# A change to a kernel

A Trainium2 kernel in raw Bass. Each change is traced through the code before it is run; then its result is given, and at the end why.

## The inputs

From the reference program:

~~~python
D_MODEL = 2048
BATCH = 1
SEQ = 256
DEPTH = 1
GRID_W = 64
CTX_LEN = 256
EPS = 1e-6
MLA_HEADS = 8
MLA_NOPE = 128
MLA_ROPE = 64
MLA_V = 128
MLA_Q_RANK = 512
MLA_KV_RANK = 512
MLA_SCALE = (MLA_NOPE + MLA_ROPE) ** -0.5
ROPE_BASE = 10000.0
NA_HEADS = 4
NA_HEAD_DIM = 128
NA_KH = 8
NA_KW = 16
NA_SCALE = NA_HEAD_DIM ** -0.5
FN_GROUPS = 4
FN_CH = 128
MLA_WIDTH = MLA_HEADS * MLA_V
NA_WIDTH = NA_HEADS * NA_HEAD_DIM
FN_WIDTH = FN_GROUPS * FN_CH
MIX_WIDTH = MLA_WIDTH + NA_WIDTH + FN_WIDTH
IN_SPLITS = (MLA_Q_RANK, MLA_KV_RANK, MLA_ROPE, NA_WIDTH, NA_WIDTH, NA_WIDTH, FN_WIDTH)
IN_COLS = sum(IN_SPLITS)
D_FF = 5632
CONV_W = 3
Q_BLOCK = 128
HEAD_DIM = 64
A_Q_HEADS = 16
A_KV_HEADS = 4
A_GROUP = A_Q_HEADS // A_KV_HEADS
WINDOW = 128
B_HEADS = 16
BLOCK = 128
D_FF_2 = ((8 * D_MODEL // 3 + 255) // 256) * 256
A_Q_W = A_Q_HEADS * HEAD_DIM
A_KV_W = A_KV_HEADS * HEAD_DIM
B_W = B_HEADS * HEAD_DIM
IN_WIDTH = sum(IN_SPLITS_2)
_drawn_inputs = setup_inputs
def setup_inputs(seed=0):
    out = dict(first_inputs(seed))
    for name, value in second_inputs(seed + 1).items():
        if name != "x":
            out[name + "_2"] = value
    return out
def setup_inputs(seed=0):
    import zlib
    import numpy as np
    out = dict(_drawn_inputs(seed))
    spreads = {}
    factors = {'g_attn': 7.577,
     'g_ffn': 3.292,
     'g_q': 8.0,
     'g_kv': 8.0,
     'na_rpb': 8.0,
     'conv_b': 4.058,
     'norm_mix_g_2': 5.144,
     'sink_logits_2': 17.777,
     'norm_ffn_g_2': 4.065,
     'norm_final_g_2': 7.653}
    for name, (base, spread) in spreads.items():
        noise = np.random.default_rng([zlib.crc32(name.encode()), seed]).standard_normal(out[name].shape)
        drawn = base * np.exp(spread * noise) if base else spread * noise
        out[name] = __import__('jax').numpy.asarray(drawn.astype(out[name].dtype))
    for name, factor in factors.items():
        out[name] = (out[name] * factor).astype(out[name].dtype)
    return out
~~~

## The kernel

This version passes the check below. Parts that the changes do not touch are left out, as marked.

~~~python
from contextlib import ExitStack
import numpy as np
import concourse.bass as bass
from concourse import mybir
F32 = mybir.dt.float32
F32R = mybir.dt.float32r
ALU = mybir.AluOpType
ACT = mybir.ActivationFunctionType
AX_X = mybir.AxisListType.X
P = 128
D = 2048
T = 256
KT = D // P
FF = 5632
FT = FF // P
R = 4
RR = 6
LEAD = R
LAG = 2
CH = 1024
GW = 512
CPG = KT // 2
EPS = 1e-6
BIG = 1e30
MLA_H, NOPE, ROPE, VD, RANK = 8, 128, 64, 128, 512
RT = RANK // P
MLA_SCALE = (NOPE + ROPE) ** -0.5
NA_H, NA_ROWS, GRID_W, NA_KH, NA_KW = 4, 4, 64, 8, 16
NA_SCALE = 128 ** -0.5
FN_G = 4
HEADS = MLA_H + NA_H
A_H, A_KV, B_H, HD = 16, 4, 16, 64
PAIRS = A_H // 2
# ... lines 34 to 38 left out
for _name, _n in (("b_first", 4 * KT), ("b_late", 4 * KT), ("g_attn", KT), ("g_ffn", KT),
                  ("g_q", RT), ("g_kv", RT), ("conv_w", 3 * 2 * FT), ("conv_b", 2 * FT),
                  ("g_final", KT), ("g_mix2", KT), ("g_ffn2", KT), ("g_final2", KT),
                  ("sink", 2 * A_H), ("eps", 1)):
# ... lines 43 to 53 left out
for _s, _n in (("kn", CPG), ("vn", CPG), ("uqn", 4), ("uqr", 2), ("ukn", 4), ("ukv", 4), ("f", CPG), ("qn", CPG),
               ("out", 4 * CPG), ("up", 22 * CPG), ("down", 2 * FT),
               ("qa", 2 * CPG), ("kva", CPG), ("qkb", 4 * CPG), ("vb", 2 * CPG), ("gates", 8 * CPG),
               ("bra", 16), ("brb", 16), ("out2", 4 * CPG), ("up2", 22 * CPG), ("down2", 2 * FT)):
# ... lines 58 to 60 left out
BASE = {s: AT[(s, 0)] for s in dict.fromkeys(q[0] for q in CHUNKS)}
# ... lines 62 to 65 left out
for _s, _per in (("kn", 2), ("vn", 2), ("ukn", 2), ("ukv", 2), ("qn", 2), ("f", 2)):
# ... lines 67 to 85 left out
FIRST_EXTRA = {}
_n = 0
for _c in range(N_CHUNKS):
    FIRST_EXTRA[_c] = _n
# ... lines 90 to 101 stand in the diff
O2_AT = {7: (0, 1), 8: (2,), 9: (3, 4, 5, 6, 7)}
ROWS = {}
N_ROWS = 0
for _s, _n in (("kva", 2), ("vb", 4)):
    ROWS[_s] = N_ROWS
    N_ROWS += _n
NORM = {}
_t = 0
for _i, (_s, _n) in enumerate((("ffn", KT), ("fin", KT), ("mix2", KT), ("ffn2", KT), ("fin2", KT))):
# ... lines 111 to 119 left out
    for half, where in enumerate((pos // GRID_W, pos % GRID_W)):
# ... lines 121 to 152 left out
def two_blocks(nc, stream, cvec_d, c_bc_d, vecs_d, xc_d, x_d, rpb, w_fnet, base_tab, rope_tab, dft_tab, na_mask,
               stick_tab, dist_tab, outT):
    ctx = ExitStack()
    with ctx:
        def sem(name):
            return ctx.enter_context(nc.semaphore(name))
# ... lines 159 to 168 left out
        hi, _ = place("hi", [P, R, CH], F32R)
        lo, _ = place("lo", [P, R, CH], F32R)
        x, home = place("x", [P, KT, T])
        tmp, tmp_at = place("tmp", [P, 4, T])
        base, _ = place("base", [P, 2 * P + 2])
        ident, ones, pick = base[:, 0:P], base[:, P:2 * P], base[0:4, 2 * P:2 * P + 2]
# ... lines 175 to 191 left out
        pair, both_at = place("pair", [P, KT, 2, T], F32R)
        reg = top[0]
        assert reg + 96 * K1 <= nc.sbuf_usable_end, reg + 96 * K1 - nc.sbuf_usable_end
        both, _ = place("both", [P, KT, 2, 2, T], F32R, both_at)
# ... lines 196 to 200 left out
        qn, _ = place("qn", [P, NA_H, T], at=reg + 48 * K1)
# ... lines 202 to 207 left out
        qnope, _ = place("qnope", [P, MLA_H, T], at=home)
# ... lines 209 to 216 left out
        of_raw, _ = place("of_raw", [P, FN_G, T], at=reg + 88 * K1)
        hid, _ = place("hid", [P, FT, 2, T], F32R, reg)
        sq_acc, _ = place("sq_acc", [P, 2, 2, T], at=reg + 88 * K1)
        sq_slot, _ = place("sq_slot", [P, 2, 2, T], at=reg + 92 * K1)
        gate, _ = place("gate", [P, 4, T], at=reg + 88 * K1)
        val, _ = place("val", [P, 4, T], at=reg + 92 * K1)
        qa, _ = place("qa", [P, PAIRS, T], at=reg)
        ka, _ = place("ka", [P, 2, T], at=reg + 8 * K1)
        va, _ = place("va", [P, 2, A_KV * HD], at=reg + 10 * K1)
        qkb, _ = place("qkb", [P, 2 * PAIRS, T], at=reg + 12 * K1)
# ... lines 227 to 237 left out
        ps = ctx.enter_context(nc.psum_tensor("ps", [P, 8, 512], F32))
# ... lines 239 to 241 left out
        def half(bank, i):
            return ps[:, bank, i * T:(i + 1) * T]
# ... lines 244 to 254 left out
        hi_ready, lo_ready, weights_used, extra_used = sem("hi_ready"), sem("lo_ready"), sem("weights_used"), sem("extra_used")
# ... lines 256 to 271 left out
        flipped, flips_copied, mixed = sem("flipped"), sem("flips_copied"), sem("mixed")
        bias_masked = sem("bias_masked")
        fn_copied = sem("fn_copied")
        o_raw, om_hi, om_lo, on_hi, on_lo, of_hi, of_lo = (sem("o_raw"), sem("om_hi"), sem("om_lo"), sem("on_hi"),
                                                           sem("on_lo"), sem("of_hi"), sem("of_lo"))
        uv_done, uv_copied, spec_done, spec_copied, fn_done = (sem("uv_done"), sem("uv_copied"), sem("spec_done"),
                                                              sem("spec_copied"), sem("fn_done"))
        sums_ready, rows_copied, resid = sem("sums_ready"), sem("rows_copied"), sem("resid")
        sq_piece, sq_added, sq_sum, mix_ms, x_between = (sem("sq_piece"), sem("sq_added"), sem("sq_sum"), sem("mix_ms"),
# ... lines 281 to 288 left out
        sw_scores, sw_biased, sw_max, sw_neg = sem("sw_scores"), sem("sw_biased"), sem("sw_max"), sem("sw_neg")
        sw_exps, sw_sum, sw_probs, sw_flip, sw_flipc = (sem("sw_exps"), sem("sw_sum"), sem("sw_probs"),
                                                       sem("sw_flip"), sem("sw_flipc"))
        sb_z, sb_zb, sb_ln, sb_sp, sb_suffix, sb_d, sb_a = (sem("sb_z"), sem("sb_zb"), sem("sb_ln"), sem("sb_sp"),
# ... lines 293 to 298 stand in the diff
        def split_view(part, c, k, n):
            return part[:, c % R, 0:k * n].rearrange("p (k n) -> p k n", k=k)
        def split_hi(e, a, b):
            for c in range(a, min(b, N_CHUNKS)):
                p = POS[("weights", c)]
                e.wait_ge(landed[p % RR], 16 * (p // RR + 1))
                if c >= R:
                    e.wait_ge(weights_used, c - R + 1)
                if CHUNKS[c][0] == "kr":
                    src = raw_of(p)[:, 0:CH // 2].rearrange("p (k n) -> p k n", n=ROPE)
                    dst = hi[:, c % R, :].rearrange("p (k j n) -> p k j n", j=2, n=ROPE)
                    e.activation(dst[:, :, 0], src, ACT.Copy)
                    e.activation(dst[:, :, 1], src, ACT.Copy).then_inc(hi_ready, 1)
                else:
                    e.activation(hi[:, c % R, :], raw_of(p), ACT.Copy).then_inc(hi_ready, 1)
        def split_lo(e, a, b):
            for c in range(a, min(b, N_CHUNKS)):
                p = POS[("weights", c)]
                e.wait_ge(hi_ready, c + 1)
                if CHUNKS[c][0] == "kr":
                    src = raw_of(p)[:, 0:CH // 2].rearrange("p (k n) -> p k n", n=ROPE)
                    dst = lo[:, c % R, :].rearrange("p (k j n) -> p k j n", j=2, n=ROPE)
                    top_ = hi[:, c % R, :].rearrange("p (k j n) -> p k j n", j=2, n=ROPE)
                    e.tensor_tensor(dst[:, :, 0], src, top_[:, :, 0].bitcast(F32), ALU.subtract)
                    e.tensor_tensor(dst[:, :, 1], src, top_[:, :, 1].bitcast(F32), ALU.subtract).then_inc(lo_ready, 1)
                else:
                    e.tensor_tensor(lo[:, c % R, :], raw_of(p), hi[:, c % R, :].bitcast(F32), ALU.subtract)\
                        .then_inc(lo_ready, 1)
                for i in range(FIRST_EXTRA[c], FIRST_EXTRA[c] + EXTRA.get(c, 0)):
                    late_dot(e, i)
# ... lines 329 to 344 left out
        def group(e, c0, n_chunks, kpc, w, jobs, need=None):
            for ch in range(n_chunks):
                c = c0 + ch
                e.wait_ge(lo_ready, c + 1)
                for k in range(kpc):
                    kt = ch * kpc + k
                    if need is not None:
                        need(kt)
                    last = jobs(kt, split_view(hi, c, kpc, w)[:, k], split_view(lo, c, kpc, w)[:, k],
                                kt == 0, kt == n_chunks * kpc - 1)
                last.then_inc(weights_used, 1)
        def features(e, bank, whi, wlo, act, first, last):
            out = ps[:, bank, :]
            both_ = act.rearrange("p s t -> p (s t)")
            if first:
                e.matmul(out, whi, both_, start=True, stop=False)
                return e.matmul(out[:, T:2 * T], wlo, act[:, 0, :], start=False, stop=False)
            e.matmul(out[:, T:2 * T], wlo, act[:, 0, :], start=False, stop=False)
            return e.matmul(out, whi, both_, start=False, stop=last)
        def three(e, out, whi, wlo, ahi, alo, first, last):
            e.matmul(out, whi, ahi, start=first, stop=False, skip_group_check=True)
            e.matmul(out, whi, alo, start=False, stop=False, skip_group_check=True)
            return e.matmul(out, wlo, ahi, start=False, stop=last, skip_group_check=True)
# ... lines 368 to 371 left out
        def tok(tt):
            return slice(tt * P, (tt + 1) * P)
        @block.sync
        def _(e):
            e.dma_start(cvec[:], cvec_d).then_inc(s_c, 16)
            e.dma_start(base[:], base_tab).then_inc(s_base, 16)
            def load(p):
                if p >= RR:
                    kind, i = SEQ[p - RR]
                    if kind == "weights":
                        e.wait_ge(lo_ready, i + 1)
# ... lines 383 to 398 left out
                load(p)
            ov = outT.rearrange("(t p) n -> p t n", p=P)
            for i in range(4):
                e.wait_ge(scaled, NORM["fin2"][0] + 4 * (i + 1))
# ... lines 403 to 409 stand in the diff
                e.wait_ge(sq_added, n - 1)
            if scale is None:
                e.activation(sq_slot[:, n % 2], src, ACT.Square).then_inc(sq_piece, 1)
            else:
                e.activation(sq_slot[:, n % 2, 0], src[:, 0], ACT.Square, scale=scale[:, 0:1])
                e.activation(sq_slot[:, n % 2, 1], src[:, 1], ACT.Square, scale=scale[:, 1:2]).then_inc(sq_piece, 1)
        def add_square(e, n, acc, first, apart=1):
            e.wait_ge(sq_piece, n + 1)
            if first:
                e.tensor_copy(acc, sq_slot[:, n % 2]).then_inc(sq_added, 1)
            else:
                e.wait_ge(sq_added, n + 1 - apart)
                e.tensor_tensor(acc, acc, sq_slot[:, n % 2], ALU.add).then_inc(sq_added, 1)
        def sum_squares(e, n, acc, bank):
            e.wait_ge(sq_added, n)
            for k in range(2):
                m = e.matmul(ps[:, bank, 0:T], ones, acc[:, k, :], start=(k == 0), stop=(k == 1))
            m.then_inc(sq_sum, 1)
        def root(e, name):
            idx, n = NORM[name][2], NORM[name][3]
            e.wait_ge(sq_sum, N_SUM[name])
# ... lines 431 to 439 left out
        def norm_scale(e, name, t, src, g, slot=0, out=None):
            if out is None:
                out = tmp[:, t % 4, :]
            e.scalar_tensor_tensor(out=out, in0=src, scalar=g, in1=rinv[:, slot, :], op0=ALU.mult, op1=ALU.mult)\
                .then_inc(scaled, 1)
        PAIRED = {}
        _n = 0
        for _s in ("ffn", "mix2", "ffn2"):
            PAIRED[_s] = _n
# ... lines 449 to 456 stand in the diff
                if t:
                    next_split(e, name, t - 1, split_hi)
                e.wait_ge(scaled, NORM[name][0] + t + 1)
                b = 0.0 if shift is None else shift(t)
                e.activation(pair[:, t, 0, :], tmp[:, t % 4, :], ACT.Copy if shift is None else ACT.Identity, bias=b)\
                    .then_inc(norm_hi, 1)
            next_split(e, name, KT - 1, split_hi)
        def norm_lo_part(e, name, t, shift=None):
            e.wait_ge(norm_hi, PAIRED[name] + t + 1)
            h = pair[:, t, 0, :].bitcast(F32)
            if shift is None:
                e.tensor_tensor(pair[:, t, 1, :], tmp[:, t % 4, :], h, ALU.subtract).then_inc(norm_lo, 1)
            else:
                e.scalar_tensor_tensor(out=pair[:, t, 1, :], in0=tmp[:, t % 4, :], scalar=shift(t), in1=h,
                                       op0=ALU.add, op1=ALU.subtract).then_inc(norm_lo, 1)
# ... lines 472 to 480 left out
        GT1, SH2, SC2, GT2 = (KT * i for i in range(4))
        def shift2(t):
            return late[:, SH2 + t:SH2 + t + 1]
        RES = {"out": 0, "down": 16, "out2": 32, "down2": 48}
        @block.gpsimd
        def _(e):
# ... lines 487 to 496 left out
            e.tensor_tensor(sq_acc[:, 0], sq_slot[:, 0], sq_slot[:, 1], ALU.add).then_inc(c_added, 1)
            for m in range(1, RT):
                e.wait_ge(c_sq, 2 + m + 1)
                e.wait_ge(c_added, m)
                e.tensor_tensor(sq_acc[:, 1], sq_acc[:, 1], sq_slot[:, (m - 1) % 2], ALU.add).then_inc(c_added, 1)
        @block.scalar
        def _(e):
# ... lines 504 to 506 left out
            e.activation(csplit[:, :, 0:2], csil[:], ACT.Copy).then_inc(csplit_hi, 1)
# ... lines 508 to 532 left out
            for kt in range(KT):
                to = mod_end(kt) + 4
# ... lines 535 to 545 left out
            to = BASE["kn"] + 2
# ... lines 547 to 569 left out
            e.activation(tmp[:, 0, :], half(6, 0), ACT.Copy).then_inc(kr_copied, 1)
            e.activation(kre[0:64, 1, :], ps[0:64, 6, T:2 * T], ACT.Copy).then_inc(kr_copied, 1)
            e.activation(kro[64:P, 1, :], ps[64:P, 6, T:2 * T], ACT.Copy).then_inc(kr_copied, 1)
            at = upto(at, "kn", CPG - 1)
            e.wait_ge(weights_used, BASE["kn"] + CPG)
            for m in range(4):
                e.activation(kn[:, m], by_two(ps[:, (7, 0, 1, 2)[m], :]), ACT.Copy).then_inc(kn_copied, 1)
            at = upto(at, "vn", 5)
            e.wait_ge(c_stat, 1)
            e.activation(std[:], half(7, 0), ACT.Sqrt, bias=vec("eps"), scale=1.0 / RANK).then_inc(c_std, 1)
# ... lines 580 to 586 left out
            e.wait_ge(weights_used, BASE["vn"] + CPG)
            for tt in range(4):
                e.activation(vn[:, tt, :], ps[:, 3 + tt, :], ACT.Copy).then_inc(vn_copied, 1)
# ... lines 590 to 595 left out
            for gg in range(2):
                e.wait_ge(weights_used, BASE["ukv"] + 2 * (gg + 1))
# ... lines 598 to 609 left out
            N = 2 * HEADS
            for n in range(N + 2):
                h, t = n // 2, n % 2
                if n == 2 * CPG:
                    e.wait_ge(weights_used, BASE["qn"] + CPG)
                    e.activation(qn[:, 0:2, :], by_two(ps[:, 1, :]), ACT.Copy).then_inc(qn_copied, 1)
                    e.activation(qn[:, 2:4, :], by_two(ps[:, 2, :]), ACT.Copy).then_inc(qn_copied, 1)
                if n < N:
                    e.wait_ge(negmax, n + 1)
                    if n >= 4:
                        e.wait_ge(flipped, n - 3)
                    src = ps[:, 3 + n % 3, :] if h < MLA_H else prob[:, h % 2, t, :]
# ... lines 622 to 637 stand in the diff
                    if n == CPG:
                        e.wait_ge(weights_used, BASE["f"] + CPG)
                        for tt in range(2):
                            e.activation(f_sb[:, tt, :], ps[:, 1 + tt, :], ACT.Copy).then_inc(f_copied, 1)
                    at = upto(at, "qn", n - CPG + 1)
                elif n in OUT_STEP:
                    at = upto(at, "out", OUT_STEP[n] + 1)
                if n in (9, 10, 11, 12):
                    e.wait_ge(uv_done, n - 8)
                    e.activation(uv[:, n - 9, :], ps[:, 7, :], ACT.Copy).then_inc(uv_copied, 1)
# ... lines 648 to 651 left out
                if n == 21:
                    e.wait_ge(om_lo, 4)
                    e.dma_start(x[:], x_d).then_inc(x_again, 16)
                if 1 <= n <= N:
# ... lines 656 to 658 left out
                    if hh >= 2:
                        e.wait_ge(mixed, hh - 1)
                    e.activation(probT[:, hh % 2, :, (i % 2) * P:(i % 2 + 1) * P],
                                 ps[:, 6, :].rearrange("p (k q) -> p k q", k=4), ACT.Copy).then_inc(flips_copied, 1)
                if n >= 3 and n % 2:
                    hh = (n - 3) // 2
                    e.wait_ge(mixed, hh + 1)
                    if hh < MLA_H:
# ... lines 667 to 672 stand in the diff
                e.preload_act_table_set("sqrt_and_others")
                for g in range(4):
                    to = min(b + (g + 1) * size + LEAD + CPG, end - 1)
                    split_hi(e, at, to)
                    at = max(at, to)
                    squares_of(g)
                split_hi(e, end - 1, end)
            def resid_squares(stage, n):
                def squares_of(g):
                    for i in range(2):
                        e.wait_ge(resid, RES[stage] + 4 * g + 2 * i + 2)
                        square(e, n + 2 * g + i, x[:, 4 * g + 2 * i:4 * g + 2 * i + 2, :])
                return squares_of
            def resid_squares_twice(g):
                for i in range(2):
                    e.wait_ge(resid, RES["down"] + 4 * g + 2 * i + 2)
# ... lines 689 to 695 stand in the diff
            def ffn(s_up, s_down, n_ffn, conv):
                def turn(j):
                    b = BASE[s_up] + TURN * j
                    u = SUMS[s_up] + 8 * j
                    def centre_tap(group_, buf, m):
                        f = FT * group_ + m + 4 * j
                        e.activation(buf[:, m, :], tmp[:, m, :], ACT.Identity, bias=vec("conv_b", f),
                                     scale=vec("conv_w", 2 * FT + f)).then_inc(centre, 1)
                    def hidden(m):
                        e.wait_ge(prod, 44 * n_ffn + m + 1 + 4 * j)
                        e.activation(hid[:, 4 * j + m, 0, :], val[:, m, :], ACT.Copy).then_inc(hid_hi, 1)
                    for m in range(4):
                        c = b + LEAD + CPG + 2 * m
                        split_hi(e, c, c + 2)
                        e.wait_ge(sums_ready, u + m + 1)
                        if conv:
                            centre_tap(0, gate, m)
                        else:
                            e.activation(gate[:, m, :], tmp[:, m, :], ACT.Silu).then_inc(silu_done, 1)
                    for m in range(4):
                        c = b + LEAD + 2 * CPG + 2 * m
                        split_hi(e, c, c + 2)
                        if conv:
                            e.wait_ge(sides, 2 * m + 2 + 16 * j)
                            e.activation(gate[:, m, :], gate[:, m, :], ACT.Silu).then_inc(silu_done, 1)
                            e.wait_ge(sums_ready, u + 4 + m + 1)
# ... lines 722 to 734 left out
            e.wait_ge(sq_added, SQ["ffn2"])
            e.dma_start(dist[:], dist_tab).then_inc(s_dist, 16)
            for g in range(2):
                for m in range(4):
                    e.wait_ge(sums_ready, SUMS["qa"] + 4 * g + m + 1)
                    e.activation(qa[:, 4 * g + m, :], tmp[:, m, :], ACT.Copy, scale=HD ** -0.5).then_inc(tmp_read, 1)
# ... lines 741 to 745 left out
            e.wait_ge(weights_used, BASE["kva"] + CPG)
# ... lines 747 to 837 left out
        def _(e):
# ... lines 839 to 873 left out
            to = BASE["kn"] + 2
# ... lines 875 to 880 left out
            for m in range(RT):
                e.wait_ge(ckv_hi, m + 1)
                e.scalar_tensor_tensor(out=ckvn[:, m, 1, :], in0=ps[:, 2 + m, :], scalar=vec("g_kv", m),
                                       in1=ckvn[:, m, 0, :].bitcast(F32), op0=ALU.mult, op1=ALU.subtract).then_inc(ckv_lo, 1)
# ... lines 885 to 891 left out
            e.tensor_tensor(tmp[:, 1, :], tmp[:, 0, :], cos, ALU.mult).then_inc(kr_mul, 1)
            e.wait_ge(kr_turned, 1)
            e.tensor_tensor(tmp[:, 2, :], half(2, 0), sin, ALU.mult).then_inc(kr_mul, 1)
            e.wait_ge(kr_mul, 2)
            e.tensor_tensor(kre[0:64, 0, :], tmp[0:64, 1, :], tmp[0:64, 2, :], ALU.add).then_inc(kr_roped, 1)
            e.tensor_tensor(kro[64:P, 0, :], tmp[64:P, 1, :], tmp[64:P, 2, :], ALU.add).then_inc(kr_roped, 1)
# ... lines 898 to 905 left out
            for g in range(6):
                if g < 4:
                    e.wait_ge(weights_used, BASE["uqn"] + g + 1)
                    dst = qnope[:, 2 * g:2 * g + 2, :]
                else:
                    e.wait_ge(weights_used, BASE["uqr"] + 2)
# ... lines 912 to 917 left out
            for g in range(4):
                e.wait_ge(weights_used, BASE["ukn"] + g + 1)
# ... lines 920 to 923 left out
                if g == 1:
                    for b in range(2):
                        e.wait_ge(q_turned, 2 * b + 2)
                        q = qrope[:, 2 * b:2 * b + 2, :]
                        e.tensor_tensor(tmp[:, 2 * b:2 * b + 2, :], by_two(ps[:, 3 + b, :]),
                                        sin.unsqueeze(1).to_broadcast([P, 2, T]), ALU.mult).then_inc(q_sin, 1)
                        e.tensor_tensor(q, q, cos.unsqueeze(1).to_broadcast([P, 2, T]), ALU.mult).then_inc(q_cos, 1)
                        e.wait_ge(q_sin, b + 1)
                        e.wait_ge(q_cos, b + 1)
                        e.tensor_tensor(q, q, tmp[:, 2 * b:2 * b + 2, :], ALU.add).then_inc(q_roped, 1)
# ... lines 934 to 941 stand in the diff
                    if h >= MLA_H:
                        if n == 2 * MLA_H:
                            e.wait_ge(bias_masked, NA_H)
                        e.wait_ge(flipped, n - 3)
                        pb = prob[:, h % 2, t, :]
                        e.scalar_tensor_tensor(out=pb[:, 0:T], in0=bk[:, 0:T], scalar=NA_SCALE,
                                               in1=bias[:, h - MLA_H, t, :], op0=ALU.mult, op1=ALU.add)\
                            .then_inc(biased, 1)
                        e.tensor_scalar(pb[:, T:2 * T], bk[:, T:2 * T], NA_SCALE, None, ALU.mult).then_inc(biased, 1)
                        e.wait_ge(biased, 2 * (n - 2 * MLA_H + 1))
# ... lines 952 to 955 left out
                    e.tensor_scalar(small[:, 24 + n:25 + n], small[:, n:n + 1],
                                    -(MLA_SCALE if h < MLA_H else 1.0), None, ALU.mult).then_inc(negmax, 1)
# ... lines 958 to 969 left out
                if n < N:
                    e.wait_ge(exps, n + 1)
                    e.reciprocal(small[:, 72 + n:73 + n], small[:, 48 + n:49 + n]).then_inc(recips, 1)
                    e.wait_ge(recips, n + 1)
                    pb = prob[:, h % 2, t, :]
                    e.tensor_scalar(pb, pb, small[:, 72 + n:73 + n], None, ALU.mult).then_inc(probs, 1)
# ... lines 976 to 986 stand in the diff
                    e.tensor_tensor(pair[:, HEADS + c:HEADS + c + 2, 1, :], of_raw[:, c:c + 2, :],
                                    pair[:, HEADS + c:HEADS + c + 2, 0, :].bitcast(F32), ALU.subtract).then_inc(of_lo, 1)
                if n >= 2 * MLA_H + 3 and n % 2:
                    hh = (n - 3) // 2
                    e.wait_ge(on_hi, hh - MLA_H + 1)
                    e.tensor_tensor(pair[:, hh, 1, :], half(0, hh % 2), pair[:, hh, 0, :].bitcast(F32), ALU.subtract)\
                        .then_inc(on_lo, 1)
            late_bias(e, "gt1")
            def sum_out(bank, out):
                e.tensor_reduce(out, ps[:, bank, :].rearrange("p (s t) -> p t s", s=2), AX_X, ALU.add)\
                    .then_inc(sums_ready, 1)
            def add_onto_x(t, src, gt):
                g = 1.0 if gt is None else late[:, gt + t:gt + t + 1]
                e.scalar_tensor_tensor(out=x[:, t, :], in0=src, scalar=g, in1=x[:, t, :], op0=ALU.mult, op1=ALU.add)\
                    .then_inc(resid, 1)
            def residual(stage, n, t, m, gt):
                e.wait_ge(sums_ready, SUMS[stage] + n + 1)
                add_onto_x(t, tmp[:, m, :], gt)
# ... lines 1005 to 1009 left out
            def onto_x(at, stage, size, gt, end, squared_):
                b = BASE[stage]
                for g in range(4):
                    to = min(b + (g + 1) * size + LEAD, end - 1)
                    split_lo(e, at, to)
                    at = max(at, to)
                    e.wait_ge(weights_used, b + (g + 1) * size)
                    for m in range(4):
                        if g:
                            e.wait_ge(resid, RES[stage] + 4 * (g - 1) + m + 1)
                        sum_out(4 * (g % 2) + m, tmp[:, m, :])
                        if m:
                            residual(stage, 4 * g + m - 1, 4 * g + m - 1, m - 1, gt)
                        split_lo(e, at, min(at + 2, end - 1))
                        at = min(at + 2, end - 1)
# ... lines 1025 to 1051 stand in the diff
                    e.scalar_tensor_tensor(out=ffn_gain[:], in0=late[:, SC2:SC2 + KT], scalar=1.0,
# ... lines 1053 to 1059 stand in the diff
                def turn(j):
                    b = BASE[s_up] + TURN * j
                    u = SUMS[s_up] + 8 * j
                    def taps(group_, buf, m):
                        f = FT * group_ + m + 4 * j
                        e.wait_ge(centre, 4 * group_ + m + 1 + 8 * j)
                        e.scalar_tensor_tensor(out=buf[:, m, 1:T], in0=tmp[:, m, 0:T - 1], scalar=vec("conv_w", f),
# ... lines 1067 to 1071 left out
                    def product(m):
# ... lines 1073 to 1076 left out
                        else:
                            e.wait_ge(sums_ready, u + 4 + m + 1)
# ... lines 1079 to 1085 left out
                    e.wait_ge(weights_used, b + CPG)
# ... lines 1087 to 1095 left out
                    e.wait_ge(weights_used, b + 2 * CPG)
# ... lines 1097 to 1122 left out
            e.scalar_tensor_tensor(out=rinv[:, 1, :], in0=ps[:, STAT["mix2"], 0:T], scalar=1.0 / D, in1=rinv[:, 1, :],
                                   op0=ALU.mult, op1=ALU.mult).then_inc(mix_ms, 1)
# ... lines 1125 to 1268 left out
        def _(e):
# ... lines 1270 to 1297 left out
            def first(kt):
# ... lines 1299 to 1301 left out
                whi, wlo = hi[:, c % R], lo[:, c % R]
# ... lines 1303 to 1461 left out
            def mix(h):
# ... lines 1463 to 1467 left out
                else:
                    e.wait_ge(on_lo, h - MLA_H)
# ... lines 1470 to 1472 left out
                m.then_inc(mixed, 1)
            def qn_chunk(i):
                c = BASE["qn"] + i
                e.wait_ge(lo_ready, c + 1)
# ... lines 1477 to 1482 left out
                r.then_inc(weights_used, 1)
            def f_chunk(i):
                c = BASE["f"] + i
                e.wait_ge(lo_ready, c + 1)
# ... lines 1487 to 1493 left out
                r.then_inc(weights_used, 1)
# ... lines 1495 to 1505 left out
            def fourier_channels(a):
# ... lines 1507 to 1510 left out
                for i in range(2):
                    for s in range(2):
                        m = e.matmul(half(7, i), dft_c[:, s * P:(s + 1) * P], uv[:, 2 * a + i, s * T:(s + 1) * T],
                                     start=(s == 0), stop=(s == 1))
                m.then_inc(spec_done, 1)
            def fourier_weights(a):
                if a == 0:
                    e.wait_ge(spec_copied, 2)
                else:
                    e.wait_ge(fn_copied, 1)
# ... lines 1521 to 1530 stand in the diff
                    elif kt < HEADS:
                        e.wait_ge(on_lo, kt - MLA_H + 1)
                    else:
                        e.wait_ge(of_lo, (kt - HEADS) // 2 + 1)
                    for m in range(4):
# ... lines 1536 to 1542 stand in the diff
                    fourier_weights(1)
                if n < N:
                    score(n)
                if n < CPG:
# ... lines 1547 to 1549 left out
                elif n in OUT_STEP:
                    out_chunk(OUT_STEP[n])
                if n in (9, 10, 11, 12):
                    fourier_tokens(n - 9)
                if n in (13, 14):
                    fourier_channels(n - 13)
                if n == 15:
# ... lines 1557 to 1565 stand in the diff
                        r = features(e, banks[m], whi[:, m * P:(m + 1) * P], wlo[:, m * P:(m + 1) * P], act(kt), first_, last)
                    return r
                return jobs
            def px(kt):
                return pair[:, kt]
            def po(kt):
                return pair[:, 2 * OUT_K[kt // 2] + kt % 2]
            def normed(name):
                return lambda kt: e.wait_ge(norm_lo, PAIRED[name] + kt + 1)
            e.wait_ge(exps, N)
            e.wait_ge(flips_copied, N)
            group(e, BASE["out"] + CPG, CPG, 2, GW, wide((3, 4, 5, 6), po))
# ... lines 1578 to 1592 stand in the diff
                    for g in range(2):
                        e.wait_ge(sums_ready, SUMS[s_up] - 4 + 4 * g + 8 * j)
                        group(e, BASE[s_up] + (2 * j + g) * CPG, CPG, 2, GW, wide(range(4 * g, 4 * g + 4), px),
                              need=normed(name) if j == 0 and g == 0 else None)
                def hidden(kt):
                    e.wait_ge(hid_lo, 44 * n_ffn + kt + 1)
                for g in range(4):
                    e.wait_ge(sums_ready, SUMS[s_down] - 4 + 4 * g)
                    b = 4 * (g % 2)
                    group(e, BASE[s_down] + g * FT // 2, FT // 2, 2, GW, wide(range(b, b + 4), lambda kt: hid[:, kt]),
# ... lines 1603 to 1610 stand in the diff
            e.wait_ge(sums_ready, SUMS["qa"] + 4)
            def kva_jobs(kt, whi, wlo, first_, last):
                for m in range(2):
                    features(e, m, whi[:, m * P:(m + 1) * P], wlo[:, m * P:(m + 1) * P], px(kt), first_, last)
                for tt in range(2):
                    r = tokens(e, ps[:, 2 + tt, 0:T], whi[:, T:2 * T], wlo[:, T:2 * T], px(kt)[:, 0, tok(tt)],
                               px(kt)[:, 1, tok(tt)], first_, last)
                return r
            group(e, BASE["kva"], CPG, 2, GW, kva_jobs)
            e.wait_ge(sums_ready, SUMS["qa"] + 8)
            for g in range(4):
                if g == 1:
                    e.wait_ge(rows_copied, ROWS["kva"] + 2)
                e.wait_ge(sums_ready, SUMS["qkb"] - 4 + 4 * g)
                b = 4 - 4 * (g % 2)
                group(e, BASE["qkb"] + g * CPG, CPG, 2, GW, wide(range(b, b + 4), px))
            e.wait_ge(sums_ready, SUMS["qkb"] + 12)
# ... lines 1628 to 1634 left out
            e.wait_ge(sums_ready, SUMS["qkb"] + 16)
# ... lines 1636 to 1639 left out
            def bra_chunk(c):
                jobs = wide((0, 1, 2, 3), px)
                e.wait_ge(lo_ready, BASE["bra"] + c + 1)
                e.wait_ge(o2_lo, c + 1)
                for k in range(2):
                    kt = 2 * c + k
                    last = jobs(kt, split_view(hi, BASE["bra"] + c, 2, GW)[:, k],
                                split_view(lo, BASE["bra"] + c, 2, GW)[:, k], kt == 0, kt == PAIRS - 1)
                last.then_inc(weights_used, 1)
            def gate_chunks(g, a, b):
# ... lines 1650 to 1653 left out
                for ch in range(a, b):
                    c = BASE["gates"] + g * CPG + ch
                    e.wait_ge(lo_ready, c + 1)
                    for k in range(2):
                        kt = 2 * ch + k
                        whi, wlo = split_view(hi, c, 2, GW)[:, k], split_view(lo, c, 2, GW)[:, k]
                        for m in range(4):
# ... lines 1661 to 1666 left out
                            last = e.matmul(out, wlo[:, w], pair[:, kt, 0, :], start=False, stop=(kt == KT - 1),
# ... lines 1668 to 1767 left out
            for br, stage in enumerate(("bra", "brb")):
                for g in range(0 if br else 1, 4):
                    if br or g >= 2:
                        e.wait_ge(sums_ready, SUMS[stage] + 4 * (g - 1))
# ... lines 1772 to 1775 left out
                    group(e, BASE[stage] + 4 * g, 4, 2, GW, wide(range(b, b + 4), lambda kt: pair[:, 8 * br + kt]),
                          need=split_mix)
            e.wait_ge(sums_ready, SUMS["brb"] + 12)
            for g in range(4):
                e.wait_ge(sums_ready, SUMS["out2"] - 4 + 4 * g)
# ... lines 1781 to 1789 stand in the diff
    wide = np.zeros(rpb.shape[:2] + (2 * GRID_W - 1,), rpb.dtype)
    o = GRID_W - NA_KW
    wide[:, :, o:o + 2 * NA_KW - 1] = rpb
    return np.stack([wide[:, :, GRID_W - 1 - w:2 * GRID_W - 1 - w] for w in range(GRID_W)])
def lay_stream(g):
# ... lines 1795 to 1805 left out
    qa = w_in2[:, 0:A_H * HD].reshape(D, 2, 2, 4, HD).transpose(0, 1, 3, 2, 4).reshape(D, A_H * HD)
# ... lines 1807 to 1894 left out
~~~

## The check

Each version is built for the chip and then run in the instruction-level simulator with its race detector on. The run must end, and the outputs must be finite and agree with the reference within bounds. A version can fail by a data race, a semaphore race, a deadlock, NaN or inf, wrong values, a read of memory that it has not written, or a refusal by the build. The simulator fills memory that was never written with NaN and refuses most reads of bytes that still belong to an earlier tile. The race detector takes semaphore waits and drains, with what follows from them, as order. Queue order serves between TensorE's matmuls and transposes, except in the row-tile case below; on another engine it does not order a compute instruction's write after an earlier compute instruction's read, whatever the distance. It also counts as data races, when nothing orders them, two engines on one PSUM bank and 32-partition quadrant, reads included; two matmuls from different row tiles of one tiling mode into one bank and quadrant; and two Pool instructions in which different Q7 cores both read or both write the same 16 partitions, the cores being counted from each operand's start partition. A wait on an engine's compute instruction covers its earlier compute instructions. Most reads of SBUF or PSUM bytes last written under another tensor's name are refused, padding included.

## Change 1, to the kernel above

~~~diff
--- before.py
+++ after.py
@@ -90,12 +90,13 @@
     _n += EXTRA.get(_c, 0)
 OUT_K = [0, 2, 1, 3, 6, 7, 4, 5]
 TURN = 2 * CPG
-OUT_STEP = {16: 0, 17: 1, 18: 2, 19: 3, 20: 4, 21: 5, 24: 6}
-OM_STEP = {16: (0, 2), 18: (1, 3)}
+OUT_STEP = {16: 0, 17: 1, 18: 2, 19: 3, 21: 4, 23: 5, 24: 6}
+OM_HI_STEP = {12: 0, 14: 2, 15: 1, 18: 3}
+OM_LO_STEP = {12: 0, 14: 2, 18: 3}
 OM_ORDER = {0: 1, 2: 2, 1: 3, 3: 4}
 SUMS = {}
 N_SUMS = 0
-for _s, _n in (("out", 8), ("up", 88), ("down", 16), ("qa", 8), ("kva", 2), ("qkb", 16),
+for _s, _n in (("out", 12), ("up", 88), ("down", 16), ("qa", 8), ("kva", 2), ("qkb", 16),
                ("bra", 16), ("brb", 16), ("out2", 16), ("up2", 88), ("down2", 16)):
     SUMS[_s] = N_SUMS
     N_SUMS += _n
@@ -293,6 +294,7 @@
                                                            sem("sb_suffix"), sem("sb_d"), sem("sb_a"))
         sb_step = sem("sb_step")
         mixed2, o2_raw, o2_hi, o2_lo = sem("mixed2"), sem("o2_raw"), sem("o2_hi"), sem("o2_lo")
+        out_column, out_last_square = sem("out_column"), sem("out_last_square")
         block = ctx.enter_context(nc.Block())
         def raw_of(p):
             return raw[:, p % RR, :]
@@ -403,7 +405,7 @@
                 e.dma_start(ov[:, 4 * i:4 * i + 4, :], x[:, 4 * i:4 * i + 4, :]).then_inc(stored, 16)
             e.wait_ge(stored, 64)
         STAT = {"ffn": 0, "fin": 0, "mix2": 1, "ffn2": 0, "fin2": 0}
-        SQ = {"ffn": 0, "fin": 8, "ffn2": 24, "fin2": 32}
+        SQ = {"ffn": 0, "fin": 7, "ffn2": 23, "fin2": 31}
         N_SUM = {"ffn": 1, "fin": 2, "ffn2": 4, "fin2": 5}
         def square(e, n, src, scale=None):
             if n >= 2:
@@ -449,8 +451,8 @@
             _n += NORM[_s][3]
         AFTER_NORM = {"ffn": "up", "mix2": "qa", "ffn2": "up2"}
         def next_split(e, name, t, split):
-            if t >= 5 and t % 2:
-                c = BASE[AFTER_NORM[name]] + LEAD + (t - 5) // 2
+            if t >= (3 if name == "ffn" else 5) and t % 2:
+                c = BASE[AFTER_NORM[name]] + LEAD - 1 + (t - 3) // 2
                 split(e, c, c + (1 if t < KT - 1 else 3))
         def norm_hi_part(e, name, shift=None):
             for t in range(KT):
@@ -622,16 +624,15 @@
                     e.activation(prob[:, h % 2, t, :], src, ACT.Exp, bias=small[:, 24 + n:25 + n],
                                  scale=MLA_SCALE if h < MLA_H else 1.0,
                                  accum_out=small[:, 48 + n:49 + n]).then_inc(exps, 1)
-                if n in OM_STEP:
-                    for c in OM_STEP[n]:
-                        if c % 2:
-                            e.wait_ge(mixed, MLA_H)
-                        e.wait_ge(o_raw, 2 * c + 2)
-                        e.activation(pair[:, 2 * c:2 * c + 2, 0, :], qnope[:, 2 * c:2 * c + 2, :], ACT.Copy).then_inc(om_hi, 1)
-                if n in (18, 19):
-                    c = 2 * (n - 18)
+                if n in OM_HI_STEP:
+                    c = OM_HI_STEP[n]
+                    e.wait_ge(weights_used, BASE["qn"] + 4)
+                    e.wait_ge(o_raw, 2 * c + 2)
+                    e.activation(pair[:, 2 * c:2 * c + 2, 0, :], qnope[:, 2 * c:2 * c + 2, :], ACT.Copy).then_inc(om_hi, 1)
+                if n == 17:
                     e.wait_ge(fn_copied, 2)
-                    e.activation(pair[:, HEADS + c:HEADS + c + 2, 0, :], of_raw[:, c:c + 2, :], ACT.Copy).then_inc(of_hi, 1)
+                    for c in (0, 2):
+                        e.activation(pair[:, HEADS + c:HEADS + c + 2, 0, :], of_raw[:, c:c + 2, :], ACT.Copy).then_inc(of_hi, 1)
                 if n < CPG:
                     at = upto(at, "f", n + 1)
                 elif n < 2 * CPG:
@@ -667,6 +668,29 @@
                         e.activation(qnope[:, hh, :], half(0, hh % 2), ACT.Copy).then_inc(o_raw, 1)
                     else:
                         e.activation(pair[:, hh, 0, :], half(0, hh % 2), ACT.Copy).then_inc(on_hi, 1)
+            def out_squares(g):
+                for i in range(2):
+                    t = 4 * g + 2 * i
+                    if t < KT - 2:
+                        e.wait_ge(resid, RES["out"] + t + 2)
+                        square(e, SQ["ffn"] + 2 * g + i, x[:, t:t + 2, :])
+                    else:
+                        e.wait_ge(sq_added, SQ["ffn"] + 6)
+                        for a in range(2):
+                            e.wait_ge(resid, RES["out"] + t + a + 1)
+                            e.activation(sq_slot[:, 1, a], x[:, t + a, :], ACT.Square).then_inc(out_last_square, 1)
+            def out_onto_x(at):
+                b = BASE["out"]
+                end = b + 4 * CPG
+                e.preload_act_table_set("sqrt_and_others")
+                for g in range(3):
+                    to = min(b + (g + 1) * CPG + LEAD + CPG, end)
+                    split_hi(e, at, to)
+                    at = max(at, to)
+                    out_squares(g)
+                split_hi(e, at, end + 2)
+                out_squares(3)
+                split_hi(e, end + 2, end + 3)
             def onto_x(at, stage, size, squares_of):
                 b = BASE[stage]
                 end = b + 4 * size + LEAD
@@ -689,7 +713,7 @@
                     t = 4 * g + 2 * i
                     square(e, SQ["fin"] + 2 * (2 * g + i), x[:, t:t + 2, :])
                     square(e, SQ["fin"] + 2 * (2 * g + i) + 1, x[:, t:t + 2, :], vec("g_final", t, 2))
-            onto_x(at, "out", CPG, resid_squares("out", SQ["ffn"]))
+            out_onto_x(at)
             e.dma_start(stick[:], stick_tab).then_inc(s_stick, 16)
             root(e, "ffn")
             norm_hi_part(e, "ffn", shift2)
@@ -934,8 +958,15 @@
                 at = upto(at, "ukn", g + 1)
             at = upto(at, "ukv", 4)
             N = 2 * HEADS
+            def om_low(c):
+                e.wait_ge(om_hi, OM_ORDER[c])
+                e.wait_ge(mixed, MLA_H if c % 2 else MLA_H // 2)
+                e.tensor_tensor(pair[:, 2 * c:2 * c + 2, 1, :], qnope[:, 2 * c:2 * c + 2, :],
+                                pair[:, 2 * c:2 * c + 2, 0, :].bitcast(F32), ALU.subtract).then_inc(om_lo, 1)
             for n in range(N + 2):
                 h, t = n // 2, n % 2
+                if n == 18:
+                    om_low(1)
                 if n < N:
                     e.wait_ge(scores, n + 1)
                     bk = ps[:, 3 + n % 3, :]
@@ -976,11 +1007,8 @@
                 if n in (13, 14):
                     e.wait_ge(spec_done, n - 12)
                     e.tensor_copy(spec[:, 2 * (n - 13):2 * (n - 13) + 2, :], by_two(ps[:, 7, :])).then_inc(spec_copied, 1)
-                if n in OM_STEP:
-                    for c in OM_STEP[n]:
-                        e.wait_ge(om_hi, OM_ORDER[c])
-                        e.tensor_tensor(pair[:, 2 * c:2 * c + 2, 1, :], qnope[:, 2 * c:2 * c + 2, :],
-                                        pair[:, 2 * c:2 * c + 2, 0, :].bitcast(F32), ALU.subtract).then_inc(om_lo, 1)
+                if n in OM_LO_STEP:
+                    om_low(OM_LO_STEP[n])
                 if n in (18, 19):
                     c = 2 * (n - 18)
                     e.wait_ge(of_hi, n - 17)
@@ -1025,27 +1053,27 @@
                     residual(stage, 4 * g + 3, 4 * g + 3, 3, gt)
                     squared_(g)
                 split_lo(e, end - 1, end)
-            b, end = BASE["out"], BASE["up"] + LEAD
-            for g in range(4):
-                to = min(b + (g + 1) * CPG + LEAD, end - 1)
+            b, end = BASE["out"], BASE["up"]
+            for g in range(3):
+                to = min(b + (g + 1) * CPG + LEAD, end)
                 split_lo(e, at, to)
                 at = max(at, to)
                 e.wait_ge(weights_used, b + (g + 1) * CPG)
                 if g == 0:
                     e.wait_ge(x_again, 16)
                 for m in range(4):
-                    if g in (0, 3):
-                        add_onto_x(4 * g + m, half((1 if g == 0 else 3) + m // 2, m % 2), GT1)
+                    if g == 0:
+                        add_onto_x(m, half(1 + m // 2, m % 2), GT1)
                     else:
                         if g == 2:
                             e.wait_ge(resid, 4 + m + 1)
                         sum_out(((3, 4, 5, 6), (7, 0, 1, 2))[g - 1][m], tmp[:, m, :])
                         if m:
                             residual("out", 4 * (g - 1) + m - 1, 4 * g + m - 1, m - 1, GT1)
-                    if g < 3:
-                        split_lo(e, at, min(at + 2, end - 1))
-                        at = min(at + 2, end - 1)
-                if g in (1, 2):
+                    to = min(at + 2, end)
+                    split_lo(e, at, to)
+                    at = max(at, to)
+                if g:
                     residual("out", 4 * g - 1, 4 * g + 3, 3, GT1)
                 if g == 2:
                     late_bias(e, "second")
@@ -1053,7 +1081,18 @@
                                            in1=vec("g_ffn", 0, KT), op0=ALU.add, op1=ALU.mult).then_inc(late_gain, 1)
                     e.wait_ge(late_gain, 1)
                 squared("ffn")(g)
-            split_lo(e, at, end)
+            split_lo(e, at, end + 2)
+            for m in range(4):
+                if m < 3:
+                    e.wait_ge(out_column, m + 1)
+                else:
+                    e.wait_ge(weights_used, end)
+                e.wait_ge(resid, 8 + m + 1)
+                sum_out(3 + m, tmp[:, m, :])
+                residual("out", 8 + m, 12 + m, m, GT1)
+                if m == 2:
+                    add_square(e, SQ["ffn"] + 6, sq_acc[:, 0], False)
+            split_lo(e, end + 2, end + 3)
             inv_rms(e, "ffn")
             norm_apply(e, "ffn", lambda t: ffn_gain[:, t:t + 1], shift2)
             def ffn(s_up, s_down, n_ffn, conv, gt, then):
@@ -1521,10 +1560,10 @@
                 for i in range(2):
                     m = e.matmul(half(7, i), wfn[:, 2 * a + i, :], spec[:, 2 * a + i, :], start=True, stop=True)
                 m.then_inc(fn_done, 1)
-            def out_chunk(i):
+            def out_chunk(i, ks=(0, 1)):
                 c = BASE["out"] + i
                 e.wait_ge(lo_ready, c + 1)
-                for k in range(2):
+                for k in ks:
                     kt = 2 * OUT_K[i] + k
                     if kt < MLA_H:
                         e.wait_ge(om_lo, OM_ORDER[kt // 2])
@@ -1536,7 +1575,8 @@
                         r = three(e, half(1 + m // 2, m % 2), split_view(hi, c, 2, GW)[:, k, tok(m)],
                                   split_view(lo, c, 2, GW)[:, k, tok(m)], pair[:, kt, 0], pair[:, kt, 1],
                                   i == 0 and k == 0 and m % 2 == 0, i == CPG - 1 and k == 1)
-                r.then_inc(weights_used, 1)
+                if 1 in ks:
+                    r.then_inc(weights_used, 1)
             N = 2 * HEADS
             for n in range(N + 2):
                 if n == 2 * CPG:
@@ -1557,9 +1597,11 @@
                     fourier_weights(0)
                 if 1 <= n <= N:
                     flip(n - 1)
+                if n == N + 1:
+                    out_chunk(CPG - 1, (0,))
                 if n >= 3 and n % 2:
                     mix((n - 3) // 2)
-            out_chunk(CPG - 1)
+            out_chunk(CPG - 1, (1,))
             def wide(banks, act, n=4):
                 def jobs(kt, whi, wlo, first_, last):
                     for m in range(n):
@@ -1578,15 +1620,27 @@
             e.wait_ge(on_lo, NA_H)
             e.wait_ge(resid, 4)
             group(e, BASE["out"] + 2 * CPG, CPG, 2, GW, wide((7, 0, 1, 2), po))
-            e.wait_ge(sums_ready, SUMS["out"] + 2)
+            e.wait_ge(sums_ready, SUMS["out"] + 4)
             def last_out(kt, whi, wlo, first_, last):
-                for m in range(4):
-                    a = po(kt)
-                    r = three(e, half(3 + m // 2, m % 2), whi[:, tok(m)], wlo[:, tok(m)], a[:, 0], a[:, 1],
-                              first_ and m % 2 == 0, last)
-                return r
-            group(e, BASE["out"] + 3 * CPG, CPG, 2, GW, last_out)
-            sum_squares(e, 8, sq_acc[:, 0], STAT["ffn"])
+                return wide((3, 4, 5, 6), po)(kt, whi, wlo, first_, False)
+            group(e, BASE["out"] + 3 * CPG, CPG - 2, 2, GW, last_out)
+            c = BASE["up"] - 2
+            e.wait_ge(lo_ready, c + 2)
+            for m in range(4):
+                for k in range(4):
+                    r = features(e, 3 + m, split_view(hi, c + k // 2, 2, GW)[:, k % 2, tok(m)],
+                                 split_view(lo, c + k // 2, 2, GW)[:, k % 2, tok(m)], po(KT - 4 + k), False, k == 3)
+                    if m == 3 and k == 1:
+                        r.then_inc(weights_used, 1)
+                r.then_inc(out_column if m < 3 else weights_used, 1)
+            e.wait_ge(sums_ready, SUMS["out"] + 8)
+            e.wait_ge(sq_added, SQ["ffn"] + 7)
+            for k in range(2):
+                e.matmul(ps[:, STAT["ffn"], 0:T], ones, sq_acc[:, 0, k, :], start=(k == 0), stop=False)
+            for k in range(2):
+                e.wait_ge(out_last_square, k + 1)
+                r = e.matmul(ps[:, STAT["ffn"], 0:T], ones, sq_slot[:, 1, k, :], start=False, stop=(k == 1))
+            r.then_inc(sq_sum, 1)
             def ffn(s_up, s_down, n_ffn, name, stat_no):
                 e.wait_ge(std_ready, stat_no)
                 for j in range(11):
@@ -1603,8 +1657,8 @@
                           need=hidden if g == 0 else None)
                 e.wait_ge(sums_ready, SUMS[s_down] + 16)
             ffn("up", "down", 0, "ffn", NORM["ffn"][2] + 1)
-            sum_squares(e, 24, sq_acc[:, 0], STAT["fin"])
-            sum_squares(e, 24, sq_acc[:, 1], STAT["mix2"])
+            sum_squares(e, SQ["ffn2"], sq_acc[:, 0], STAT["fin"])
+            sum_squares(e, SQ["ffn2"], sq_acc[:, 1], STAT["mix2"])
             for g in range(2):
                 group(e, BASE["qa"] + g * CPG, CPG, 2, GW, wide(range(4 * g, 4 * g + 4), px),
                       need=None if g else normed("mix2"))
@@ -1781,9 +1835,9 @@
                 b = 4 * (g % 2)
                 group(e, BASE["out2"] + g * CPG, CPG, 2, GW, wide(range(b, b + 4), lambda kt: pair2[:, kt]),
                       need=None if g else lambda kt: e.wait_ge(m_lo, kt + 1))
-            sum_squares(e, 32, sq_acc[:, 0], STAT["ffn2"])
+            sum_squares(e, SQ["fin2"], sq_acc[:, 0], STAT["ffn2"])
             ffn("up2", "down2", 1, "ffn2", NORM["ffn2"][2] + 1)
-            sum_squares(e, 40, sq_acc[:, 0], STAT["fin2"])
+            sum_squares(e, SQ["fin2"] + 8, sq_acc[:, 0], STAT["fin2"])
 _ORDER = ("stream", "cvec", "c_bc", "vecs", "xc", "x", "rpb", "w_fnet", "base_tab", "rope_tab", "dft_tab", "na_mask",
           "stick_tab", "dist_tab")
 def toeplitz(rpb):
~~~

### Trace

1. Hunks in order.
- Constants: `OUT_STEP` moves chunks 4 and 5 to n=21 and 23. `OM_STEP` splits into `OM_HI_STEP` and `OM_LO_STEP`. `SUMS["out"]` grows to 12.
- New semaphores `out_column`, `out_last_square`.
- `SQ` offsets become 0, 7, 23, 31.
- `next_split` starts at t=3 for "ffn".
- Scalar: `om_hi` at n=12, 14, 15, 18; both `of_hi` at n=17; new `out_squares`, `out_onto_x`.
- Vector: `om_low` at n=12, 14, 18 (start), 18; last `out` group reads banks 3 to 6 by columns.
- Tensor: `out_chunk` takes `ks`; the last group goes through `features`; statistic goes from `sq_acc` and `sq_slot[:, 1]` into bank 0; `sum_squares` counts come from `SQ`.

2. `om_hi` counts. Scalar order is c=0, 2, 1, 3, giving 1, 2, 3, 4, which equals `OM_ORDER`. Vector order is c=0 (12), 2 (14), 1 (start of 18), 3 (18), so `om_lo` counts also match. `o_raw` reaches hh+1 at n=2hh+3: c=0 needs 2 (n=5), c=2 needs 6 (n=13), c=1 needs 4, c=3 needs 8 (n=17). All come earlier in Scalar's own queue.

3. Does the early hi write at n=12 overwrite something still read? `pair` and `both` share `both_at`, and a kt of `both` is 4 KiB against 2 KiB of `pair`, so `pair[2c+a, b]` is `both[c, a, b]`. In `kre`, index 0 is roped and index 1 is a plain copy of columns T:2T, so the inner index is x against context. The hi half (b=0) then lies on x parts of kt 0 to 3. qn chunks 0 and 1 should be their last readers, and `wait_ge(weights_used, BASE["qn"] + 4)` covers chunks 0 to 3. Closed for hi, with the body of `qn_chunk` left out.

4. The old code had odd c wait `mixed` 8 before hi; now only `om_low` waits it (`MLA_H if c % 2 else MLA_H // 2`). Is the hi write of c=1 at n=15 exposed? The thing protected is read by `mix`, so it fits MLA values in the free context parts: 16 KiB over kt 0 to 7, even kt for heads 0-3 and odd kt for heads 4-7. Only lo writes (b=1) touch those. The placement lines are left out, but the waits fit that layout exactly. `of_lo` on kt 6 and 7 comes after the `mixed` 8 wait at the start of Vector's n=18.

5. Cycle at Vector's n=18? `om_low(1)` needs `om_hi` 3 (Scalar n=15) and `mixed` 8 (Tensor n=17). Tensor's n=17 needs `out_chunk(1)` (kt 4, 5, `om_lo` 2, Vector n=14), `flip(16)` (probabilities of Vector n=16) and `flips_copied` up to 16 (Scalar n=16). None needs Vector n=18. At n=12, `om_hi` 1 needs qn chunk 3, issued at Tensor n=11. No cycle.

6. `fn_copied` 2 at Scalar n=17: `fourier_weights(1)` runs at the start of Tensor n=16 and waits `fn_copied` 1. Had Scalar made the first copy at n=16 or later, it would wait on `negmax` 17 and so on score 16 behind that wait, and the passing code would hang. The first copy is thus at n=15 if Scalar makes it. The second copy's line is left out; n=16 is the natural place. If Vector makes it, Scalar's exp of n=17 is issued already and Vector can proceed. `of_hi` 1 and 2 are met at Vector n=18 and 19.

7. Out chunks: i=4 and 5 read kt 12 to 15 (`of_lo` from n=18, 19) at n=21 and 23. i=6 reads kt 8, 9 at n=24: `on_lo` 2 comes at n=21. `out_chunk(7, (0,))` at n=25 reads kt 10: `on_lo` 3 comes from n=23. Then `mix(11)`, then k=1 with `on_lo` 4. `weights_used` is raised only with `1 in ks`, so once.

8. Ring counts, b=`BASE["out"]`, end=b+32.
- Scalar splits to b+20, b+28, b+32; the last hi in each waits `weights_used` b+16, b+24, b+28.
- Vector reaches b+20, b+28, b+32 through the 2-chunk steps. PE group 1 needs no residual, group 2 needs `resid` 4, group 3 needs sums 4; each is issued by Vector before the split that depends on it.
- Chunks end, end+1 need `weights_used` end-2, which six `last_out` chunks give. Chunk end+2 needs end-1, given at m=3, k=1, after the last read of chunk end-2. The final increment gives end.
- `next_split` t=3 takes up+3 (needs end); t=5 takes up+4 as before; t=15 takes up+9 to up+11; `turn` starts at up+12. No gap.

9. Late vectors: `late_bias(e, "second")` at g=2 now runs after splits to b+32, not b+35. Could `EXTRA` hang late dots on up+0 to up+2? `EXTRA` and `late_bias` are left out, so this stays open; no printed line shows dots there.

10. Last group arithmetic: `po(0..11)` through `wide` with last False, then `po(KT - 4 + k)` for k=0..3, chunk c+k//2, row k%2, columns `tok(m)`. Every kt is used once and the stop is at k=3. `sum_out` adds both halves as `features` requires. Banks 3-6: group 1's sums 1 to 4 are awaited. Vector reads bank 3+m after `out_column` m+1, or `weights_used` end for m=3, while Tensor is on another bank. No bank conflict.

11. tmp: the last group waits `resid` 9+m, covering t=8+m, before `sum_out` overwrites `tmp[:, m]`. Sums number 4+4+4=12.

12. Up group 0 waits `SUMS["up"] - 4`=8, yet writes bank 3, whose last sum is number 9. Is it a race? `ffn` first waits `std_ready`. That follows `sq_sum` 1, whose matmuls wait `out_last_square` 2, for which Scalar waited `resid` 16, after all twelve sums. Ordered. The statistic's bank 0 was group 2's m=1; sums 8 is awaited.

13. Squares: pieces 0 to 5 in g=0..2, piece 6 in slot 0 after `sq_added` 5. Slot 1 is rewritten after `sq_added` 6. Vector adds piece 6 at m=2, needing `sq_piece` 7, for which Scalar needs `resid` 14, issued at m=1. Tensor waits `sq_added` 7. The next use of slot 1, n=7 of "fin", comes after Scalar's `root` waited `sq_sum` 1. Is stale `gate`/`val` data involved? Squares are written before each read. Totals 7, +16=23, +8=31, +8=39 match the new `sum_squares` arguments. Hard counts inside left-out `squared` cannot be seen.

14. Operands: `sq_slot` has `sq_acc`'s type and shape, so those matmuls are as legal. The four accumulate with one start and one stop.

15. Weighing: no printed line gives a fault. The riskiest access is the early `pair` hi write over `both`, closed by the `weights_used` `BASE["qn"] + 4` wait; the bank 3 rewrite closes through `std_ready`. Open are the late-dot schedule and the placement of values. The forecast is a pass.

Verdict before the run: it passes the check (chance of passing: 77 in 100).

### Result

The version passed the check. It also gave the right result on a Trainium2 chip.

## Why change 1 passed

A near version failed with a data race:

~~~text
PsumBankConflict: PSUM bank conflict (core 0): PE WRITE(ps) and the earlier DVE READ(ps) both use PSUM bank 6, partitions 0-31, and nothing orders them: the earlier instruction is DVE instruction #591 and engine PE is only synchronized with DVE instructions through #589.
Prior Instruction I-7362 : DVE TensorReduce out=[dt.float32@tmp_53_set+768:[[1024, 128], [1, 256]]] in=[dt.float32@ps_set+3072:[[4096, 128], [1, 256], [256, 2]]] op=AluOpType.add axis=AxisListType.X  update:S[sums_ready]++1
[cut]
~~~

From that version to this one:

~~~diff
--- before.py
+++ after.py
@@ -1621,5 +1621,5 @@
             e.wait_ge(resid, 4)
             group(e, BASE["out"] + 2 * CPG, CPG, 2, GW, wide((7, 0, 1, 2), po))
-            e.wait_ge(sums_ready, SUMS["out"] + 2)
+            e.wait_ge(sums_ready, SUMS["out"] + 4)
             def last_out(kt, whi, wlo, first_, last):
                 return wide((3, 4, 5, 6), po)(kt, whi, wlo, first_, False)
~~~

The easiest place to break is the reuse of PSUM banks 3 to 6 by the last `out` group. Group 1 fills those banks, and Vector empties them with four `sum_out` reads in the order `(3, 4, 5, 6)`, each raising `sums_ready` by one. The new `last_out` runs `wide((3, 4, 5, 6), po)`, so its first kt writes all four banks. Its wait must therefore cover four sums, which `e.wait_ge(sums_ready, SUMS["out"] + 4)` does.

The near version waited only for `SUMS["out"] + 2`. That count had been enough before change 1, when the last group wrote `half(3 + m // 2, m % 2)`, banks 3 and 4 only. With four banks that count does not cover the reads of banks 5 and 6, and the read of bank 6 is left unordered. The message shows this: the DVE TensorReduce reads `ps_set+3072`, which is element 6 × 512, bank 6. It is DVE #591, while PE is synchronized only through #589. The sums are not successive instructions: by the printed loop Vector issues the sum of bank 5, a residual, the lo splits of chunks b+24 and b+25, and then the sum of bank 6. The group's first `lo_ready` wait, for chunk b+24, fits #589, and it covers the earlier sum of bank 5. So only bank 6 was exposed, the bank that the message names.

The rule comes from the message and the check's text: two engines on one bank and 32-partition quadrant need an order. The PSUM page says the same of the chip.

The trace in hindsight. The forecast was right. Step 10 decided it: "Banks 3-6: group 1's sums 1 to 4 are awaited" is the line whose absence broke the near version, though the step did not note that the old count of 2 served two banks. Step 12 rightly closed the later reuse of banks 3 and 0 through `std_ready`, `sums_ready` and `resid`. Recounted: 12 sums, squares totals 7, 23, 31 and 39, and 30 of 32 chunks before the column loop. Steps 3 to 6 and 9 rested partly on left-out lines: the placement of the MLA values, the bodies of `qn_chunk` and `f_chunk`, the second `fn_copied`, `EXTRA` and `late_bias`. The pass settles those doubts for the simulator; the chip run gave the right result once.

To carry over. When a matmul group is changed to write more PSUM banks than before, recount the semaphore value it waits for against the reads of every bank in the new list, since a count fitted to the old banks can leave the added ones unordered.
